# A change to a kernel

A Trainium2 kernel in Tile. Each change is traced through the code before it is run; then its result is given, and at the end why.

## The inputs

From the reference program:

~~~python
D_MODEL = 2048
BATCH = 1
SEQ = 256
DEPTH = 1
MIX_WIDTH = D_MODEL
HEAD_DIM = 128
ATTN_WIDTH = MIX_WIDTH // 2
ATTN_HEADS = ATTN_WIDTH // HEAD_DIM
POOL_WIDTH = MIX_WIDTH - ATTN_WIDTH
POOL_WINDOWS = (2, 4, 8, 16)
POOL_GROUPS = len(POOL_WINDOWS)
POOL_GROUP_WIDTH = POOL_WIDTH // POOL_GROUPS
IN_WIDTH = 3 * ATTN_WIDTH + POOL_WIDTH
MOBA_BLOCK = 256
MOBA_TOPK = 3
Q_CHUNK = 64
REL_BUCKETS = 32
REL_MAX_DIST = 1024
D_FF = 256 * ((8 * D_MODEL // 3 + 255) // 256)
CONV_WIDTH = 3
EPS = 1e-6
NEG = -1e30
kernel_name = 'hybrid_moba_pool_convffn'
_drawn_inputs = setup_inputs
def setup_inputs(seed: int = 0) -> dict:
    key = jax.random.key(seed)
    ks = jax.random.split(key, 16)
    f32 = jnp.float32
    nrm = lambda k, shape, s: jax.random.normal(k, shape, f32) * s
    return {
        'x': nrm(ks[0], (BATCH, SEQ, D_MODEL), 1.0),
        'attn_norm_g': 1.0 + nrm(ks[1], (DEPTH, D_MODEL), 0.02),
        'w_in': nrm(ks[2], (DEPTH, D_MODEL, IN_WIDTH), D_MODEL ** -0.5),
        'q_norm_g': 1.0 + nrm(ks[3], (DEPTH, HEAD_DIM), 0.02),
        'k_norm_g': 1.0 + nrm(ks[4], (DEPTH, HEAD_DIM), 0.02),
        'rel_bias': nrm(ks[5], (ATTN_HEADS, REL_BUCKETS), 0.5),
        'pool_w': nrm(ks[6], (DEPTH, POOL_GROUPS, POOL_GROUP_WIDTH, POOL_GROUP_WIDTH), POOL_GROUP_WIDTH ** -0.5),
        'pool_scale': 1.0 + nrm(ks[7], (DEPTH, POOL_WIDTH), 0.1),
        'w_out': nrm(ks[8], (DEPTH, MIX_WIDTH, D_MODEL), MIX_WIDTH ** -0.5),
        'ffn_norm_g': 1.0 + nrm(ks[9], (DEPTH, D_MODEL), 0.02),
        'w_up': nrm(ks[10], (DEPTH, D_MODEL, 2 * D_FF), D_MODEL ** -0.5),
        'conv_w': nrm(ks[11], (DEPTH, CONV_WIDTH, 2 * D_FF), CONV_WIDTH ** -0.5),
        'conv_b': nrm(ks[12], (DEPTH, 2 * D_FF), 0.01),
        'w_down': nrm(ks[13], (DEPTH, D_FF, D_MODEL), D_FF ** -0.5),
    }
def setup_inputs(seed=0):
    import zlib
    import numpy as np
    out = dict(_drawn_inputs(seed))
    spreads = {}
    factors = {'attn_norm_g': 4.403, 'q_norm_g': 8.0, 'k_norm_g': 8.0, 'ffn_norm_g': 4.177, 'conv_b': 8.0}
    for name, (base, spread) in spreads.items():
        noise = np.random.default_rng([zlib.crc32(name.encode()), seed]).standard_normal(out[name].shape)
        drawn = base * np.exp(spread * noise) if base else spread * noise
        out[name] = __import__('jax').numpy.asarray(drawn.astype(out[name].dtype))
    for name, factor in factors.items():
        out[name] = (out[name] * factor).astype(out[name].dtype)
    return out
~~~

## The kernel

This version passes the check below.

~~~python
from contextlib import ExitStack
import numpy as np
import concourse.bass as bass
import concourse.tile as tile
from concourse import mybir
from concourse._compat import with_exitstack
F32 = mybir.dt.float32
F32R = mybir.dt.float32r
AF = mybir.ActivationFunctionType
OP = mybir.AluOpType
AX = mybir.AxisListType
P = 128
D = 2048
S = 256
NT = S // P
HD = 128
NH = 8
KT = D // P
DFF = 5632
NF = DFF // P
WINDOWS = (2, 4, 8, 16)
EPS = 1e-6
NEG = -1e30
L = 384
CH = 2048
HALF = CH // 2
AHEAD = 5
FROM = 36
AFTER_DOWN = (97, 145)
RAWS = 4
C_FFN, C_PS, C_QG, C_KG, C_CW, C_CB = 0, 16, 24, 25, 26, 26 + 3 * 2 * NF
NPAR = C_CB + 2 * NF
OK = (0, 4, 12, 8)
WOFF = ((32, 32), (16, 36))
THIRDS = ((0, 8), (8, 16), (16, 22))
SEVEN = 2 * (2 * ((1, 2, 3, 4, 5, 6, 7),),) + (((0, 1, 2, 3, 4), (0, 1, 2, 3)),)
EARLY = (16, 27, 37, 38, 40, 42, 44)
PLACES = ((2, 2.5, 3, 3.5, 4, 4.5, 5, 6, 6.5), (0, 0.5, 1, 1.5, 2, 2.5, 3, 4, 4.5, 5, 6, 6.5), (0, 0.5, 1, 1.5, 2, 2.5, 3, 3.5, 4))
def out_order(blocks, pools):
    a, b, *rest = blocks
    return [a[0], a[1], pools[0], b[0], pools[1], b[1], *a[2:], *b[2:]] + [h for c in rest for h in c]
def down_order(size, sevens):
    return [*sevens, *(j for j in range(size) if j not in sevens)]
def plan():
    rows = [(k, i) for i, k in enumerate(24 * ["tok"] + 25 * ["feat"])]
    makes, t = list(EARLY), 0
    for (g0, g1), sevens, places in zip(THIRDS, SEVEN, PLACES):
        c = rows[-1][1] + 1
        makes += [len(rows) + 4 * int(p) + (5 if p % 1 else 2) for p in places]
        rows += [("feat", c + i) for i in range(4 * (g1 - g0))]
        c = rows[-1][1] + 1
        for nb in range(2):
            for i, j in enumerate(down_order(g1 - g0, sevens[nb])):
                seven = j in sevens[nb]
                if seven:
                    rows.append(("sum", t))
                    t += 1
                rows.append(("rest" if seven else "tok", c + nb * (g1 - g0) + i))
    assert len(makes) == t, (len(makes), t)
    return rows, makes
def bucket(n):
    if n < 16:
        return n
    k = 0
    while n ** 16 >= 16 ** 16 * 64 ** (k + 1):
        k += 1
    return min(16 + k, 31)
@with_exitstack
def layer(ctx: ExitStack, tc: tile.TileContext, xT, wts, mix, par, rel_d, ident_d, icnt_d, out):
    nc = tc.nc
    ctx.enter_context(tc.manual_schedule())
    keep = ctx.enter_context(tc.tile_pool(name="keep", bufs=1))
    wpool = ctx.enter_context(tc.tile_pool(name="wpool", bufs=3))
    mm = ctx.enter_context(tc.tile_pool(name="mm", bufs=2, space=bass.MemoryType.PSUM))
    sm = ctx.enter_context(tc.tile_pool(name="sm", bufs=2, space=bass.MemoryType.PSUM))
    dram = ctx.enter_context(tc.tile_pool(name="dram", bufs=1, space=bass.MemoryType.DRAM))
    ectx = ExitStack()
    early = ectx.enter_context(tc.tile_pool(name="early", bufs=1))
    def acc(name):
        return mm.tile([P, 2, 512], F32, name=name, tag="acc")
    def aux(name):
        return mm.tile([P, 512], F32, name=name, tag="aux", bufs=2)
    def small(name):
        return sm.tile([P, 512], F32, name=name, tag="small")
    pv = keep.tile([P, NPAR], F32, name="pv")
    def col(c):
        return pv[:, c:c + 1]
    raws, wparts = {}, {}
    rows, makes = plan()
    mixed = [dram.tile([P, CH], F32, name=f"mixed{i}", tag=f"mixed{i}") for i in range(len(makes))]
    order = [r for c in range(len(rows)) for r in [c] + [("make", i) for i, m in enumerate(makes) if m == c]][4:]
    def width(c):
        return 1536 if rows[c][0] == "rest" else CH
    late, free, place = {}, [f"raw{i}" for i in range(RAWS)], {}
    def raw_tile(c):
        tag = place[c] = free.pop(0)
        pool = wpool if tag != f"raw{RAWS}" else late["pool"]
        return pool.tile([P, CH], F32, name="raw", tag=tag, bufs=1)
    def load(c, lo=0, n=None, queue=None):
        if c not in raws:
            raws[c] = raw_tile(c)
        if isinstance(c, tuple):
            src, n = mix[c[1]], CH
        else:
            kind, i = rows[c]
            src, n = (mixed if kind == "sum" else wts)[i], n or width(c)
        s = slice(lo, lo + n)
        (queue or nc.sync).dma_start(raws[c][:, s], src[:, s])
    def split_piece(c, lo, n):
        if c not in wparts:
            wparts[c] = high_tile(c), low_tile(c)
        wh, wl = (w[:, lo:lo + n] for w in wparts[c])
        w = raws[c][:, lo:lo + n]
        nc.scalar.activation(wh, w, AF.Copy)
        nc.vector.tensor_tensor(wl, w, wh.bitcast(F32), op=OP.subtract)
    def high_tile(c):
        o = WOFF[rows[c][0] == "feat"][0]
        return wpool.tile([P, CH + 64], F32R, name="wh", tag="wh", bufs=4)[:, o:o + CH]
    def low_tile(c):
        o = WOFF[rows[c][0] == "feat"][1]
        return wpool.tile([P, CH + 64], F32R, name="wl", tag="wl")[:, o:o + CH]
    def split_half(u):
        split_piece(u // 2, (u % 2) * HALF, HALF)
        if u % 2:
            release(u // 2)
    def split(c):
        split_piece(c, 0, CH)
        release(c)
    def high(c):
        wparts[c] = w, = (high_tile(c)[:, :width(c)],)
        nc.scalar.activation(w, raws[c][:, :width(c)], AF.Copy)
    def low(c):
        wh, = wparts[c]
        wl = low_tile(c)[:, :width(c)]
        nc.vector.tensor_tensor(wl, raws[c][:, :width(c)], wh.bitcast(F32), op=OP.subtract)
        wparts[c] = wh, wl
        release(c)
    def make(i):
        r = raws.pop(("make", i))
        t3, t2, t4 = (r[:, k * 512:(k + 1) * 512] for k in (0, 2, 3))
        nc.vector.tensor_tensor(r[:, :1024], r[:, :1024], r[:, 512:1536], op=OP.add)
        nc.vector.tensor_tensor(t2, t3, t2, op=OP.add)
        nc.vector.tensor_tensor(t4, t2, t4, op=OP.add)
        nc.sync.dma_start(mixed[i], r)
        later(2, lambda: refill(("make", i)))
    def half(u):
        c, k = where[u]
        parts = wparts.pop(c) if k else wparts[c]
        return tuple(w[:, k * HALF:(k + 1) * HALF] for w in parts)
    def release(c):
        raws.pop(c)
        refill(c)
    def refill(c):
        free.append(place.pop(c))
        load_next()
    def load_next():
        if order:
            c = order.pop(0)
            if not isinstance(c, tuple) and c < KT // 2:
                load_xT(2 * c, 2 * c + 2)
            load(c)
    def val_half(u, ps):
        ks = (u,) if u < KT - 2 else (KT - 2, KT - 1)
        parts = [half(k) for k in ks] if u < KT - 1 else st.pop("val")
        if u == KT - 2:
            st["val"] = parts
        if u == 0:
            (wh, wl), = parts
            for lo, n in FIRST:
                b, ws = lo // 512, slice(lo, lo + n)
                for a, w in ((0, wh), (1, wh), (0, wl)):
                    for t in range(NT):
                        nc.tensor.matmul(ps[b][:, t, lo % 512:lo % 512 + n], xh[:, 0, a, t * P:(t + 1) * P], w[:, ws],
                                         start=(a == 0 and w is wh and lo % 512 == 0), stop=False,
                                         skip_group_check=True)
            return
        for b in (0, 1) if u < KT - 2 else (u - KT + 2,):
            for k, (wh, wl) in zip(ks, parts):
                for t in range(NT):
                    ws, ts = slice(b * 512, (b + 1) * 512), slice(t * P, (t + 1) * P)
                    for n, (a, w) in enumerate(((0, wh), (0, wl), (1, wh))):
                        nc.tensor.matmul(ps[b][:, t, :], xh[:, k, a, ts], w[:, ws], start=False,
                                         stop=(k == KT - 1 and n == 2), skip_group_check=True)
    def tok_half(u, act, k0, ps, first, last):
        wh, wl = half(u)
        for k in range(2):
            for t in range(NT):
                ws, ts = slice(k * 512, (k + 1) * 512), slice(t * P, (t + 1) * P)
                for n, (a, w) in enumerate(((0, wh), (0, wl), (1, wh))):
                    nc.tensor.matmul(ps[:, t, :], act[:, k0 + k, a, ts], w[:, ws],
                                     start=(first and k == 0 and n == 0),
                                     stop=(last and k == 1 and n == 2))
    def feat_mm(ps, wh, wl, act, ks, first, last):
        for n, (ws, k) in enumerate(ks):
            if first == "apart" and n == 0:
                for a in range(2):
                    nc.tensor.matmul(ps[:, a * S:(a + 1) * S], wh[:, ws], act[:, k, a, :],
                                     start=(a == 0), stop=False, skip_group_check=True)
            else:
                nc.tensor.matmul(ps, wh[:, ws], act[:, k, :, :],
                                 start=(bool(first) and n == 0), stop=False, skip_group_check=True)
            nc.tensor.matmul(ps[:, S:], wl[:, ws], act[:, k, 0, :], start=False,
                             stop=(last and n == len(ks) - 1), skip_group_check=True)
    def feat_sum(ps, wh, wl, act, ks, first, last):
        for n, (ws, k) in enumerate(ks):
            for i, (w, a) in enumerate(((wh, 0), (wh, 1), (wl, 0))):
                nc.tensor.matmul(ps, w[:, ws], act[:, k, a, :], start=(first and n == 0 and i == 0),
                                 stop=(last and n == len(ks) - 1 and i == 2))
    def feat_half(u, act, k0, ps, first, last, mm=feat_mm):
        wh, wl = half(u)
        for m in range(2):
            mm(ps[m], wh, wl, act,
               [(slice(k * 256 + m * P, k * 256 + (m + 1) * P), k0 + k) for k in range(4)],
               "apart" if first and m == 0 and rows[where[u][0]][1] in AFTER_DOWN else first, last)
    xh = keep.tile([P, KT, 2, S], F32R, name="xh", tag="h")
    xboth = keep.tile([P, KT + 2 * KT * S], F32, name="xboth", tag="c")
    xin = xboth[:, KT:KT + KT * S].rearrange("p (k t) -> p k t", t=S)
    xsq = xboth[:, KT + KT * S:].rearrange("p (a n) -> p a n", a=4)
    ident = keep.tile([P, P], F32, name="ident")
    ones = keep.tile([P, P], F32, name="ones")
    def load_xT(k0, k1, queue=None):
        c = slice(KT + k0 * S if k0 else 0, KT + k1 * S)
        (queue or nc.sync).dma_start(xboth[:, c], xT[:, c])
    def x_split(k0, k1):
        for k in range(k0, k1):
            g = xboth[:, k:k + 1]
            nc.scalar.activation(xh[:, k, 0, :], xin[:, k, :], AF.Copy, scale=g)
            nc.vector.scalar_tensor_tensor(xh[:, k, 1, :], xin[:, k, :], g,
                                           xh[:, k, 0, :].bitcast(F32), op0=OP.mult, op1=OP.subtract)
    nc.vector.memset(ones, 1.0)
    PAD = 16
    rel = early.tile([NH, 32], F32, name="rel")
    rsb = early.tile([NH, L], F32, name="rsb", tag="e", bufs=3)
    icnt = early.tile([P, 4, 16], F32, name="icnt")
    v = early.tile([P, NT, NH * HD], F32, name="v")
    pa = [early.tile([P, 2, PAD + S], F32, name=f"pa{i}") for i in range(3)]
    for t_ in pa:
        nc.gpsimd.memset(t_[:, :, :PAD], 0.0)
    nc.gpsimd.memset(rsb, NEG)
    ps = small("ps_start")
    for _ in range(8):
        nc.tensor.matmul(ps[:, :P], ones, ones, start=True, stop=True)
    def x_first():
        hi, lo = xh[:, 0, 0, :], xh[:, 0, 1, :]
        nc.vector.tensor_scalar(hi, xin[:, 0, :], xboth[:, :1], None, op0=OP.mult)
        nc.vector.scalar_tensor_tensor(lo, xin[:, 0, :], xboth[:, :1], hi.bitcast(F32), op0=OP.mult, op1=OP.subtract)
    FIRST = ((0, 256), (256, 256), (512, 512))
    nc.scalar.preload_act_table_set("natural_log_exp_and_others")
    load_xT(0, 1)
    for lo, n in FIRST:
        load(0, lo, n)
    load_xT(1, 2, nc.gpsimd)
    load(0, HALF, 512, nc.gpsimd)
    load(0, HALF + 512, 512)
    for k in (2, 3):
        load_xT(k, k + 1)
        load(1, (k % 2) * HALF, HALF)
    load_xT(4, 6)
    load(2, 0, HALF)
    load(2, HALF, HALF)
    load_xT(6, 8)
    load(3)
    x_first()
    for lo, n in FIRST:
        split_piece(0, lo, n)
    x_split(1, 2)
    split_piece(0, HALF, 512)
    split_piece(0, HALF + 512, 512)
    release(0)
    x_split(2, 3)
    split_piece(1, 0, 512)
    split_piece(1, 512, 512)
    for k in range(3, AHEAD):
        x_split(k, k + 1)
        split_half(k)
    band = dram.tile([NH, 32, L], F32, name="band")
    def load_consts():
        nc.sync.dma_start(pv, par)
        nc.sync.dma_start(rel, rel_d)
        nc.sync.dma_start(ident, ident_d)
    def load_late():
        nc.sync.dma_start(icnt, icnt_d)
    def bias_rows():
        nc.gpsimd.tensor_copy(rsb[:, S - 16:S], rel[:, 16:])
        ns = [bucket(n) for n in range(S)]
        for b in range(16, ns[-1] + 1):
            n0 = ns.index(b)
            n1 = n0 + ns.count(b)
            nc.gpsimd.tensor_copy(rsb[:, S - n1:S - n0], rel[:, 31 - b:32 - b].to_broadcast([NH, n1 - n0]))
        nc.gpsimd.dma_start(band, rsb[:, None, :].to_broadcast([NH, 32, L]))
    def bias_tile(h0, queue):
        t = early.tile([P, 4, S], F32, name="T", tag="T")
        for q in range(0, P, 32):
            src = bass.AP(tensor=band.tensor, offset=band.offset + h0 * 32 * L + P - 1 - q,
                          ap=[[L - 1, 32], [32 * L, 4], [1, S]])
            queue.dma_start(t[q:q + 32], src)
        return t
    def rsqrt(dst, t, n, pool, tag):
        s, r = tag if isinstance(tag, tuple) else (pool.tile([P, n], F32, name="rs" + i, tag=tag + i)
                                                   for i in ("_s", "_r"))
        nc.scalar.activation(s, t, AF.Ln)
        nc.scalar.activation(r, s, AF.Exp, scale=-0.5)
        nc.vector.tensor_tensor(s, r, r, op=OP.mult)
        nc.vector.scalar_tensor_tensor(s, s, -0.5, t, op0=OP.mult, op1=OP.mult)
        nc.vector.scalar_tensor_tensor(dst, s, 1.5, r, op0=OP.add, op1=OP.mult)
    def mean_sq(dst, ps):
        nc.vector.tensor_scalar(dst, ps, 1.0 / D, EPS, op0=OP.mult, op1=OP.add)
    def row_scale(dst, sq, pool):
        ps = small("ps_row")
        nc.tensor.matmul(ps[:, :S], ones, sq, start=True, stop=True)
        t = pool.tile([P, S], F32, name="trow", tag="trow")
        mean_sq(t, ps[:, :S])
        rsqrt(dst, t, S, pool, "w")
        return t
    st = {}
    qs = keep.tile([P, 1], F32, name="qs")
    e1 = keep.tile([P, NT], F32, name="e1")
    rrow = keep.tile([P, S], F32, name="rrow", tag="rrow")
    def square(a):
        nc.scalar.activation(xsq[:, a, :], xin[:, 4 * a:4 * a + 4, :], AF.Square)
    def add_squares(a, b, n):
        nc.vector.tensor_tensor(xsq[:, a, :n], xsq[:, a, :n], b, op=OP.add)
    def stats1():
        sq = xsq[:, 0, :S]
        t1 = early.tile([P, NT], F32, name="t1")
        trow = row_scale(rrow, sq, early)
        for t in range(NT):
            nc.vector.tensor_tensor_reduce(sq[:, t * P:(t + 1) * P], trow[:, t * P:(t + 1) * P], ident, 1.0, 0.0,
                                           op0=OP.mult, op1=OP.add, accum_out=t1[:, t:t + 1])
        nc.vector.tensor_scalar(e1, t1, EPS, None, op0=OP.mult)
        nc.vector.scalar_tensor_tensor(qs, col(C_QG), HD ** -0.5, col(C_KG), op0=OP.mult, op1=OP.mult)
    def v_evac(ps, b):
        nc.scalar.activation(v[:, :, b * 512:(b + 1) * 512], ps, AF.Copy)
    def raw_heads(ps, name):
        n = early.tile([P, NT * 4, HD], F32, name=name + "n", tag="hn", bufs=3)
        nc.scalar.activation(n, ps.rearrange("p t (h d) -> p (t h) d", d=HD), AF.Copy)
        return n
    def head_norm(n, name):
        sq = early.tile([P, NT * 4, HD], F32, name="sq", tag="sq")
        nc.scalar.activation(sq, n, AF.Square)
        m = early.tile([P, NT * 4], F32, name="m", tag="m")
        nc.vector.tensor_reduce(m, sq, axis=AX.X, op=OP.add)
        for t in range(NT):
            nc.vector.tensor_scalar(m[:, t * 4:t * 4 + 4], m[:, t * 4:t * 4 + 4], 1.0 / HD,
                                    e1[:, t:t + 1], op0=OP.mult, op1=OP.add)
        r = early.tile([P, NT * 4], F32, name="hr", tag="hr")
        rsqrt(r, m, NT * 4, early, "h")
        nc.vector.tensor_tensor(n, n, r[:, :, None].to_broadcast([P, NT * 4, HD]), op=OP.mult)
        return turn(n.rearrange("p n d -> p (n d)"), name, NT * 4)
    def turn(src, name, n):
        x = early.tile([P, 4, n, 32], F32, name=name + "x", tag="hn" if n == 8 else "ex", bufs=3 if n == 8 else 2)
        nc.vector.transpose(x.rearrange("p j n b -> p n j b"), src.rearrange("p (n j b) -> p n j b", j=4, b=32))
        return x, dram.tile([P, 4 * n * 32], F32, name=name + "d", tag=name + "d")
    def store(xd, queue):
        x, d = xd
        queue.dma_start(d, x.rearrange("p j n b -> p (j n b)"))
    def land(dst, xd, n, queue):
        d = xd[1]
        for j in range(4):
            src = bass.AP(tensor=d.tensor, offset=d.offset + j * n * 32,
                          ap=[[4 * n * 32, 32], [32 * 4 * n * 32, 4], [1, n * 32]])
            queue.dma_start(dst[32 * j:32 * j + 32].rearrange("a i n b -> a i (n b)"), src)
    def head_T(d, name, tag):
        dst = early.tile([P, 4, NT * 4, 32], F32, name=name, tag=tag, bufs=3 if tag == "hn" else 1)
        land(dst, d, NT * 4, nc.gpsimd if tag == "hn" else nc.sync)
        return dst
    def gains(b):
        q = early.tile([P, NT * 4, 4, 32], F32, name="qT", tag="qT")
        nc.scalar.activation(q, st["qT", b].rearrange("p i n b -> p n i b"), AF.Copy, scale=qs)
        st["qT", b] = q.rearrange("p n i b -> p n (i b)")
    hst = {}
    HALVES = ((0, slice(0, P)), (1, slice(P, L)))
    def scores(h, qT, kT, T):
        j = h % 4
        ps = small("ps_s")
        for t, s in HALVES:
            nc.tensor.matmul(ps[:, s], qT[:, 4 * t + j, :], kT[:, :, j:4 * t + j + 1:4, :].rearrange("p i t b -> p t i b"),
                             start=(t == 0), stop=True, skip_group_check=True)
        e = early.tile([P, L], F32, name="e", tag="e", bufs=3)
        mx = early.tile([P, 4], F32, name="mx", tag="mx", bufs=3)
        for t, s in HALVES:
            nc.vector.tensor_tensor_reduce(e[:, s], ps[:, s], T[:, j, (1 - t) * P:], 1.0, NEG, op0=OP.add, op1=OP.max,
                                           accum_out=mx[:, t:t + 1])
        nc.vector.tensor_scalar(mx[:, :2], mx[:, :2], -1.0, None, op0=OP.mult)
        hst[h] = e, mx
        def exps():
            for t, s in HALVES:
                nc.scalar.activation(e[:, s], e[:, s], AF.Exp, bias=mx[:, t:t + 1], accum_out=mx[:, 2 + t:3 + t])
        deferred.append(exps)
    def normalise(h):
        e, mx = hst[h]
        nc.vector.reciprocal(mx[:, 2:4], mx[:, 2:4])
        for t, s in HALVES:
            nc.vector.scalar_tensor_tensor(e[:, s], e[:, s], mx[:, 2 + t:3 + t], rrow[:, :(t + 1) * P],
                                           op0=OP.mult, op1=OP.mult)
    def probs_turn(h):
        hst[h] = turn(hst[h][0], f"e{h}", 3)
    def probs_T(h):
        d = hst[h]
        eT = early.tile([P, 4, 3, 32], F32, name="eT", tag="eT", bufs=3)
        land(eT, d, 3, nc.gpsimd)
        hst[h] = eT
    def head_out(h):
        eT = hst.pop(h)
        ps = aux("ps_av")
        hs = slice(h * HD, (h + 1) * HD)
        nc.tensor.matmul(ps[:, :S], v[:, 0, hs], eT[:, :, :2, :].rearrange("p i c b -> p c i b"),
                         start=True, stop=False, skip_group_check=True)
        nc.tensor.matmul(ps[:, P:S], v[:, 1, hs], eT[:, :, 2, :], start=False, stop=True, skip_group_check=True)
        if "cat" not in st:
            st["cat"] = keep.tile([P, KT, 2, S], F32R, name="cat", tag="c")
        cat = st["cat"]
        nc.scalar.activation(cat[:, h, 0, :], ps[:, :S], AF.Copy)
        nc.vector.tensor_tensor(cat[:, h, 1, :], ps[:, :S], cat[:, h, 0, :].bitcast(F32), op=OP.subtract)
    def add_halves(dst, ps):
        nc.scalar.activation(dst, ps[:, :, S:], AF.Copy)
        while pending:
            pending.pop(0)()
        nc.vector.tensor_tensor(dst, ps[:, :, :S], dst, op=OP.add)
    def pool_window(ps, g):
        s = early.tile([P, 2, S], F32, name="pst", tag=("sq", "hn")[g % 2], bufs=(1, 3)[g % 2])
        add_halves(s, ps)
        nc.vector.tensor_tensor(pa[0][:, :, PAD:], s, rrow[:, None, :].to_broadcast([P, 2, S]), op=OP.mult)
        st["win", g] = s
    def window_sums(g, d, n):
        for _ in range(n):
            if d == WINDOWS[g]:
                return
            i = d.bit_length()
            cur, nxt = pa[0 if d == 1 else 1 + i % 2], pa[1 + (i + 1) % 2]
            nc.vector.tensor_tensor(nxt[:, :, PAD:], cur[:, :, PAD:], cur[:, :, PAD - d:PAD + S - d], op=OP.add)
            d *= 2
    def window_mean(g):
        s = st["win", g]
        cur = pa[1 + WINDOWS[g].bit_length() % 2]
        w = WINDOWS[g]
        nc.vector.tensor_tensor(cur[:, :, PAD:PAD + w], cur[:, :, PAD:PAD + w],
                                icnt[:, g:g + 1, :w].to_broadcast([P, 2, w]), op=OP.mult)
        nc.vector.scalar_tensor_tensor(s, cur[:, :, PAD:], 1.0 / w, pa[0][:, :, PAD:], op0=OP.mult, op1=OP.subtract)
    def pool_mixed(g):
        s = st.pop(("win", g))
        c = slice(8 + 2 * g, 10 + 2 * g)
        nc.scalar.activation(st["cat"][:, c, 0, :], s, AF.Copy)
        nc.vector.tensor_tensor(st["cat"][:, c, 1, :], s, st["cat"][:, c, 0, :].bitcast(F32), op=OP.subtract)
    def pool_half(u, g0):
        wh, wl = half(u)
        cat = st["cat"]
        for i in range(2):
            g = g0 - i
            ps = [(small if i else aux)("ps_pool")[:, :S] for m in range(2)]
            for m in range(2):
                feat_sum(ps[m], wh, wl, cat,
                         [(slice((2 * i + k) * 256 + m * P, (2 * i + k) * 256 + (m + 1) * P), 8 + 2 * g + k)
                          for k in range(2)], True, True)
            st["pool", i] = ps
        for i in range(2):
            g, ps = g0 - i, st.pop(("pool", i))
            parts = [(8 + 2 * g + m, ps[m], col(C_PS + 2 * g + m)) for m in range(2)]
            for k, src, gc in parts:
                nc.scalar.activation(cat[:, k, 0, :], src, AF.Copy, scale=gc)
            for k, src, gc in parts:
                nc.vector.scalar_tensor_tensor(cat[:, k, 1, :], src, gc, cat[:, k, 0, :].bitcast(F32),
                                               op0=OP.mult, op1=OP.subtract)
    steps, hooks, pre, deferred = [], [], {}, []
    hold, splits, now, agenda, firsts, pending = set(), [], [0], {}, {}, []
    where = []
    def later(n, f):
        agenda.setdefault(now[0] + n, []).append(f)
    def tok_block(post):
        box = {}
        for i in range(8):
            def run(u, i=i):
                if i == 0:
                    box["ps"] = acc("ps_tok")
                tok_half(u, xh, 2 * i, box["ps"], i == 0, i == 7)
                if i == 7:
                    post(box["ps"])
            steps.append([run])
    def feat_block(act, ks, post, final=False):
        box, runs = {}, []
        for i, k0 in enumerate(ks):
            def run(u, i=i, k0=k0):
                if i == 0:
                    box["acc"] = None if final else acc("ps_feat")
                    box["ps"] = [small("ps_feat")[:, :S] if final else box["acc"][:, m, :] for m in range(2)]
                feat_half(u, act(), k0, box["ps"], i == 0, i == len(ks) - 1, feat_sum if final else feat_mm)
                if i == len(ks) - 1:
                    post(box["ps"] if final else box["acc"])
            runs.append([run])
        return runs
    def after(u, f):
        hooks.append((u, f))
    XK = (0, 4, 8, 12)
    box_v = []
    for k in range(KT):
        def run(u):
            if u == 0:
                box_v.extend(acc("ps_val") for _ in range(2))
            val_half(u, box_v)
            if u >= KT - 2:
                nm = "kq"[u - KT + 2]
                st[nm, 0] = raw_heads(box_v[u - KT + 2], nm + "0")
        steps.append([run])
    for nm in "kq":
        tok_block(lambda ps, nm=nm: st.__setitem__((nm, 1), raw_heads(ps, nm + "1")))
    for b in range(2):
        tok_block(lambda ps, b=b: v_evac(ps, b))
    for g in (3, 2, 1, 0):
        steps += feat_block(lambda: xh, XK, lambda ps, g=g: pool_window(ps, g))
        e = len(steps)
        if g:
            after(e, lambda g=g: window_sums(g, 1, 2))
            after(e + 1, lambda g=g: (window_sums(g, 4, 2), window_mean(g)))
            after(e + 2, lambda g=g: pool_mixed(g))
        else:
            after(e, lambda g=g: (window_sums(g, 1, 1), window_mean(g)))
            after(e + 1, lambda g=g: deferred.append(lambda: pool_mixed(g)))
    for u in range(AHEAD, 8):
        pre[u - AHEAD] = lambda u=u: x_split(u, u + 1)
    for k in range(8, KT, 2):
        pre[k - 4] = lambda k=k: x_split(k, k + 2)
    for a in range(4):
        after(3 * a + 3, lambda a=a: square(a))
    after(7, lambda: add_squares(0, xsq[:, 1, :], 4 * S))
    after(13, lambda: add_squares(2, xsq[:, 3, :], 4 * S))
    after(14, lambda: add_squares(0, xsq[:, 2, :], 4 * S))
    after(15, lambda: (add_squares(0, xsq[:, 0, 2 * S:], 2 * S), add_squares(0, xsq[:, 0, S:2 * S], S)))
    after(2, load_consts)
    after(17, stats1)
    after(15, load_late)
    after(17, bias_rows)
    after(23, lambda: st.__setitem__(("T", 0), bias_tile(0, nc.gpsimd)))
    for b in range(2):
        for nm, u0, u1 in (("k", (19, 26)[b], (23, 41)[b]), ("q", (22, 36)[b], (26, 39)[b])):
            after(u0, lambda nm=nm, b=b: (st.__setitem__((nm, b), head_norm(st[nm, b], f"{nm}{b}")),
                                          store(st[nm, b], nc.gpsimd)))
            after(u1, lambda nm=nm, b=b: st.__setitem__(
                (nm + "T", b), head_T(st[nm, b], nm + "T", "kT" if nm == "k" else "hn")))
        after((31, 47)[b], lambda b=b: gains(b))
        for j in range(4):
            h = 4 * b + j
            u, ul, uo = ((32, 35, 40), (40, 44, 48), (48, 52, 55), (55, 59, 63))[h // 2]
            after(uo, lambda h=h: head_out(h))
            after(u, lambda h=h, b=b: scores(h, st["qT", b], st["kT", b], st["T", b]))
            after(u + 1, lambda h=h: (normalise(h), probs_turn(h), store(hst[h], nc.gpsimd)))
            after(ul, lambda h=h: probs_T(h))
        if b == 0:
            after(41, lambda: st.__setitem__(("T", 1), bias_tile(4, nc.sync)))
    def open_late():
        ectx.close()
        pool = ctx.enter_context(tc.tile_pool(name="late", bufs=1))
        late["pool"] = pool
        late["prow"] = pool.tile([P, 8], F32, name="prow", tag="prow")
        late["qrow"] = pool.tile([32, 3, 8], F32, name="qrow", tag="qrow")
        late["x2f"] = [block("x2f").rearrange("p (k t) -> p k t", t=S) for _ in range(4)]
        for k0, k1 in ((0, 2), (2, 4), (4, 8), (8, 12), (12, KT)):
            nc.sync.dma_start(x2_tiles(k0, k1), xT[:, KT + k0 * S:KT + k1 * S].rearrange("p (k t) -> p k t", t=S))
        late["sq"] = pool.tile([P, 2, S], F32, name="sq2", tag="y1")
        new_u()
        free.append(f"raw{RAWS}")
        load_next()
    def new_u():
        late["u"] = late["pool"].tile([P, 2, 2 + S], F32, name="u", tag="u")
        nc.gpsimd.memset(late["u"][:, :, :2], 0.0)
    def x2_tiles(k0, k1):
        return late["x2f"][k0 // 4][:, k0 % 4:k0 % 4 + k1 - k0, :]
    def scratch(name):
        return late["pool"].tile([P, 2, S], F32, name=name, tag="fs", bufs=2)
    def block(name, dt=F32):
        return late["pool"].tile([P, 1024], dt, name=name, tag="sums", bufs=6)
    def residual(ps, g):
        x2, s = x2_tiles(2 * g, 2 * g + 2), scratch("fs")
        add_halves(s, ps)
        nc.vector.tensor_tensor(x2, s, x2, op=OP.add)
        if g == 0:
            nc.scalar.activation(late["sq"], x2, AF.Square)
            return
        s = late["pool"].tile([P, 2, S], F32, name="xs", tag="y0")
        nc.scalar.activation(s, x2, AF.Square)
        nc.vector.tensor_tensor(late["sq"], late["sq"], s, op=OP.add)
    def x2_split(g):
        if "h" not in late:
            late["h"] = keep.tile([P, KT, 2, S], F32R, name="x2h", tag="h")
        x2, dst = x2_tiles(2 * g, 2 * g + 2), late["h"]
        for i in range(2):
            nc.scalar.activation(dst[:, 2 * g + i, 0, :], x2[:, i, :], AF.Copy, scale=col(C_FFN + 2 * g + i))
        for i in range(2):
            nc.vector.scalar_tensor_tensor(dst[:, 2 * g + i, 1, :], x2[:, i, :], col(C_FFN + 2 * g + i),
                                           dst[:, 2 * g + i, 0, :].bitcast(F32), op0=OP.mult, op1=OP.subtract)
    def x2_turn(q):
        if q == 0:
            late["x2"] = late["pool"].tile([P, NT, D], F32, name="x2")
        x = block("x2x").rearrange("p (n j b) -> p n j b", n=8, j=4)
        nc.vector.transpose(x.rearrange("p n j b -> p j n b"),
                            x2_tiles(4 * q, 4 * q + 4).rearrange("p j (n b) -> p j n b", b=32))
        d = dram.tile([P, 1024], F32, name="x2d", tag="x2d", bufs=2)
        nc.gpsimd.dma_start(d, x.rearrange("p n j b -> p (n j b)"))
        for i in range(4):
            for t in range(NT):
                dst = late["x2"][32 * i:32 * i + 32, t, q * 512:(q + 1) * 512]
                nc.gpsimd.dma_start(dst.rearrange("c (j f) -> c j f", j=4),
                                    bass.AP(tensor=d.tensor, offset=d.offset + t * 512 + i * 128,
                                            ap=[[1024, 32], [32 * 1024, 4], [1, 128]]))
    def sums2():
        sq, pool = late["sq"], late["pool"]
        x, r, q = sq[:, 1, :], late["prow"], late["qrow"]
        nc.vector.transpose(x, sq[:, 0, :])
        nc.vector.tensor_reduce(r, x.rearrange("p (j b) -> p j b", b=32), axis=AX.X, op=OP.add)
        for i in range(3):
            nc.vector.tensor_copy(q[:, i, :], r[32 * i + 32:32 * i + 64])
        nc.vector.tensor_tensor(q[:, 0, :], q[:, 0, :], q[:, 1, :], op=OP.add)
        nc.vector.tensor_tensor(q[:, 2, :], q[:, 2, :], r[:32], op=OP.add)
        nc.vector.tensor_tensor(q[:, 0, :], q[:, 0, :], q[:, 2, :], op=OP.add)
        d = dram.tile([32, 8], F32, name="row_d", tag="row_d")
        nc.gpsimd.dma_start(d, q[:, 0, :])
        late["row"] = pool.tile([P, 2, S], F32, name="row", tag="y0")[:, 0, :]
        nc.gpsimd.dma_start(late["row"], bass.AP(tensor=d.tensor, offset=d.offset, ap=[[0, P], [1, S]]))
    def stats2():
        late["rrow"] = keep.tile([P, S], F32, name="rrow2", tag="rrow")
        a, b = scratch("rs0"), scratch("rs1")
        t = a[:, 0, :]
        mean_sq(t.rearrange("p (j a) -> p a j", a=32), late["row"].rearrange("p (a j) -> p a j", j=8))
        rsqrt(late["rrow"], t, S, late["pool"], (a[:, 1, :], b[:, 0, :]))
    o0 = len(steps)
    outs = []
    for g in range(D // 256):
        def post(ps, g=g):
            residual(ps, g)
            if g == D // 256 - 1:
                sq = late["sq"]
                nc.vector.tensor_tensor(sq[:, 0, :], sq[:, 0, :], sq[:, 1, :], op=OP.add)
                sums2()
                x2_split(g)
        outs.append(feat_block(lambda: st["cat"], OK, post))
    pools = [[lambda u, g=g: pool_half(u, g)] for g in (3, 1)]
    steps += out_order(outs, pools)
    for g in range(D // 256 - 1):
        after(steps.index(outs[g][-1]) + (3 if g == 0 else 1), lambda g=g: x2_split(g))
    after(o0 + 4, open_late)
    def conv_in(ps):
        s = scratch("fs")
        add_halves(s, ps)
        nc.vector.tensor_tensor(late["u"][:, :, 2:], s, late["rrow"][:, None, :].to_broadcast([P, 2, S]), op=OP.mult)
    def conv(f0_, which, apart=None):
        u = late["u"]
        y = late["pool"].tile([P, 2, S], F32, name="y", tag=f"y{which}")
        z = [scratch("z") for _ in range(2)]
        def half_of(m):
            f = f0_ + m
            cw = [col(C_CW + i * 2 * NF + f) for i in range(3)]
            nc.scalar.activation(y[:, m, :], u[:, m, 2:], AF.Identity, scale=cw[2], bias=col(C_CB + f))
            for i in range(2):
                nc.scalar.activation(z[i][:, m, :], u[:, m, 1 - i:1 - i + S], AF.Copy, scale=cw[1 - i])
        half_of(0)
        later(apart, lambda: half_of(1)) if apart else half_of(1)
        return y, z
    def taps(y, z):
        for t in z:
            nc.vector.tensor_tensor(y, y, t, op=OP.add)
        return y
    def gate(ps, g):
        if g == 0:
            stats2()
        elif any(g == g0 for g0, _ in THIRDS):
            new_u()
        conv_in(ps)
        def rest(parts):
            y = late["gate"] = taps(*parts)
            pending.append(lambda: nc.scalar.activation(y, y, AF.Silu))
            if any(g + 1 == g1 for _, g1 in THIRDS):
                pending.pop()()
        def start():
            parts = conv(2 * g, 0)
            later(2, lambda: rest(parts))
        deferred.append(start)
    def value(ps, g, j, seven, end, late_sums):
        conv_in(ps)
        def join(y):
            if j == 0:
                late["hid"] = keep.tile([P, KT, 2, S], F32R, name="hid", tag="c")
            hid, ks = late["hid"], slice(2 * j, 2 * j + 2)
            nc.vector.tensor_tensor(y, y, late["gate"], op=OP.mult)
            high_part = lambda: nc.scalar.activation(hid[:, ks, 0, :], y, AF.Copy)
            later(1, high_part) if end else pending.append(high_part)
            later(2, lambda: rest2(y, hid, ks))
        def rest(parts):
            y = taps(*parts)
            later(1, lambda: join(y)) if end else join(y)
        def start():
            parts = conv(NF + 2 * g, 1, 1 if end else None)
            later(3 if end else 2, lambda: rest(parts))
        deferred.append(start)
        def rest2(y, hid, ks):
            nc.vector.tensor_tensor(hid[:, ks, 1, :], y, hid[:, ks, 0, :].bitcast(F32), op=OP.subtract)
            if seven and end:
                later(1, lambda: left_sums(y, j, 1, 2))
            elif seven:
                left_sums(y, j, *((2, 2) if late_sums else (None, None)))
    def left_sums(y, j, n_high, n_low):
        s = y.rearrange("p a (b n) -> p (a b) n", n=P)
        if j == 7:
            pair = [late["pool"].tile([P, n], F32R, name="sums7", tag=tag)[:, :512] for n, tag in ((516, "u"), (512, "y0"))]
        else:
            parts = block("sums", F32R)
            pair = [parts[:, :512], parts[:, 512:]]
        late["S", j] = pair = [t.rearrange("p (b n) -> p b n", n=P) for t in pair]
        for out_, a, b, op in ((3, 3, 1, OP.subtract), (1, 0, 1, OP.subtract), (0, 3, 0, OP.add), (2, 2, 0, OP.subtract)):
            nc.vector.tensor_tensor(s[:, out_, :], s[:, a, :], s[:, b, :], op=op)
        high_part = lambda: nc.scalar.activation(pair[0], s, AF.Copy)
        low_part = lambda: nc.vector.tensor_tensor(pair[1], s, pair[0].bitcast(F32), op=OP.subtract)
        if n_high:
            later(n_high, high_part)
            later(n_low, low_part)
        else:
            pending.append(high_part)
            firsts.setdefault(now[0] + 4, []).append(low_part)
    def product(ps, left, right, first, last):
        (ah, al), (wh, wl) = left, right
        for n, (a, w) in enumerate(((ah, wh), (ah, wl), (al, wh))):
            nc.tensor.matmul(ps, a, w, start=(first and n == 0), stop=(last and n == 2), skip_group_check=True)
    def quarters(c):
        return [tuple(w[:, i * 512:(i + 1) * 512] for w in wparts[c]) for i in range(wparts[c][0].shape[1] // 512)]
    def seven_mixed(u, j, run, first):
        c = where[u][0]
        t3, t1, t2, t4 = quarters(c)
        del wparts[c]
        s2, s3, _, s1 = (tuple(t[:, i, :] for t in late["S", j]) for i in range(4))
        a22 = tuple(late["hid"][:, 2 * j + 1, a, P:] for a in range(2))
        p1, p5, p6, p7 = run["p"]
        product(p6, s2, t2, first, False)
        product(p7, s3, t3, first, False)
        product(run["c"][1][0], a22, t4, (1, 0) in run["left"], False)
        product(p5, s1, t1, first, False)
    def seven_rest(u, j, run, first, last):
        c = where[u][0]
        b11, b22, b21 = quarters(c)
        del wparts[c]
        a11, a12 = (tuple(late["hid"][:, 2 * j + k, a, :P] for a in range(2)) for k in range(2))
        s4 = tuple(t[:, 2, :] for t in late["S", j])
        c0 = run["c"][0]
        product(run["p"][0], a11, b11, first, last)
        product(c0[0], a12, b21, (0, 0) in run["left"], False)
        product(c0[1], s4, b22, (0, 1) in run["left"], False)
        run["left"] &= {(1, 1)}
        if last:
            a = scratch("sa").rearrange("p a n -> p (a n)")
            nc.scalar.activation(a, run["p"][0], AF.Copy)
            deferred.append(lambda: seven_sums(run, a))
    def seven_sums(run, a):
        x2, c = late["x2"], run["x2"]
        _, p5, p6, p7 = run.pop("p")
        adds = [lambda: nc.vector.tensor_tensor(c(0, 0), a, c(0, 0), op=OP.add),
                lambda: nc.vector.tensor_tensor(c(0, 1), c(0, 1), b, op=OP.subtract),
                lambda: nc.vector.tensor_tensor(c(1, 0), d, c(1, 0), op=OP.add),
                lambda: nc.vector.tensor_tensor(c(1, 1), c(1, 1), d, op=OP.subtract)]
        if run["n"]:
            b = scratch("sb")
        else:
            b = late["pool"].tile([P, 2, S], F32, name="sb", tag="y1")
        b = b.rearrange("p a n -> p (a n)")
        nc.vector.tensor_tensor(b, a, p6, op=OP.subtract)
        if run["n"]:
            adds.pop(0)()
        d = scratch("sd").rearrange("p a n -> p (a n)")
        nc.vector.tensor_tensor(d, b, p7, op=OP.add)
        second = x2[:, :, run["n"] + 512:run["n"] + 1024]
        nc.vector.tensor_tensor(second, second, p5[:, None, :].to_broadcast([P, 2, 512]), op=OP.subtract)
        for i, f in enumerate(adds):
            f() if run["end"] else later((2 if run["n"] else 4) + 2 * min(i, 2), f)
    def eight_products(u, j, run, fresh, last, final):
        hid = late["hid"]
        parts = [half(u), half(u + 1)]
        for t in range(NT):
            for b in range(2):
                cuts, c = [(run["c"][t][b], 0, 512, (t, b) in fresh)], run["c"][t][b]
                if final and t and b:
                    cuts = [(c[:, :256], 0, 256, (t, b) in fresh), (run["spare"][:, :256], 256, 256, True)]
                for ps, lo, m, new in cuts:
                    w = slice(b * 512 + lo, b * 512 + lo + m)
                    for i, (wh, wl) in enumerate(parts):
                        act = tuple(hid[:, 2 * j + i, a, t * P:(t + 1) * P] for a in range(2))
                        product(ps, act, (wh[:, w], wl[:, w]), new and i == 0, last and i == 1)
                    if final and t and not lo:
                        run["done"](t, b * 512, 512)
                    if lo:
                        x2 = late["x2"][:, t, run["n"] + 768:run["n"] + 1024]
                        nc.vector.tensor_tensor(x2, ps, x2, op=OP.add)
                        nc.sync.dma_start(out[:, t, run["n"] + 768:run["n"] + 1024], x2)
            if last and not (final and t):
                run["done"](t, 0, 1024)
            while splits:
                splits.pop()()
    for n, ((g0, g1), sevens) in enumerate(zip(THIRDS, SEVEN)):
        ups = []
        for g in range(g0, g1):
            ups.append(feat_block(lambda: late["h"], XK, lambda ps, g=g: gate(ps, g)))
            ups.append(feat_block(lambda: late["h"], XK,
                                  lambda ps, g=g, j=g - g0, sevens=sevens, left=g1 - 1 - g: value(ps, g, j, any(j in s for s in sevens), left == 0, left == 1)))
        u0 = len(steps)
        steps += [h for b in ups for h in b]
        if n == 0:
            for q in range(4):
                after(u0 + 2 + 3 * q, lambda q=q: x2_turn(q))
        for nb in range(2):
            run = {"n": nb * 1024, "end": n == 2 and nb == 1}
            def done(t, lo, m, run=run, n=n, nb=nb):
                x2 = late["x2"][:, t, run["n"] + lo:run["n"] + lo + m]
                c = run["c"][t]
                if m == 1024:
                    parts = [(c[b], x2[:, b * 512:(b + 1) * 512]) for b in range(2)]
                else:
                    parts = [(c[lo // 512], x2)]
                for b, (ps, x) in enumerate(parts):
                    add = lambda ps=ps, x=x: nc.vector.tensor_tensor(x, ps, x, op=OP.add)
                    later(3, add) if not nb and t and b else add()
                if n == 2:
                    k = min(m, 768 - lo) if nb and t else m
                    store = lambda: nc.sync.dma_start(out[:, t, run["n"] + lo:run["n"] + lo + k], x2[:, :k])
                    store() if nb else later(9, store)
            run["done"] = done
            run["x2"] = lambda t, b, run=run: late["x2"][:, t, run["n"] + b * 512:run["n"] + (b + 1) * 512]
            fresh0 = {(t, b) for t in range(NT) for b in range(2)}
            js = down_order(g1 - g0, sevens[nb])
            for j in js:
                def chunk(u, j=j, nb=nb, run=run, sevens=sevens[nb], js=js, fresh0=fresh0, end=n == 2 and nb == 1):
                    if j == js[0]:
                        run["left"] = set(fresh0)
                        pair = [acc("ps_down") for _ in range(2)]
                        ones_ = [[f("ps_down") for f in (aux, small)] for _ in range(2)]
                        twos = [[t[:, b, :] for b in range(2)] for t in pair]
                        if nb:
                            (p6, p7), (p5, p1), (c10, c00), (c01, c11) = twos + ones_
                            run["c"] = [[c00, c01], [c10, c11]]
                        else:
                            run["c"], ((p6, p7), (p5, p1)) = ones_, twos
                        run["p"] = p1, p5, p6, p7
                        run["spare"] = twos[0][0]
                    if j in sevens:
                        seven_mixed(u, j, run, j == sevens[0])
                    else:
                        eight_products(u, j, run, run["left"], j == js[-1], end and j == js[-1])
                        run["left"] = set()
                if j == js[-1]:
                    hold.add(len(steps))
                steps.append([chunk])
                steps.append([lambda u, j=j, run=run, sevens=sevens[nb]: j in sevens and
                              seven_rest(u, j, run, j == sevens[0], j == sevens[-1])])
    for u, f in hooks:
        steps[u].append(f)
    n = len(steps)
    assert n == 2 * wts.shape[0], (n, wts.shape)
    starts = {}
    for c, (kind, i) in enumerate(rows):
        for k in range(1 if kind in ("sum", "rest") else 2):
            where.append((c, k))
        starts[len(where) - k - 1] = c
    assert n == len(where), (n, len(where))
    for u in range(n):
        if u in pre:
            pre[u]()
        if u + AHEAD < 8:
            split_half(u + AHEAD)
        elif u in starts:
            c, now[0] = starts[u] + 2, u
            for f in firsts.pop(u, ()):
                f()
            if c < FROM:
                split(c)
            if FROM - 1 <= c < len(rows) - 1:
                high(c + 1)
            if FROM <= c < len(rows):
                splits.append(lambda c=c: low(c))
                if u not in hold:
                    splits.pop()()
            for i, m in enumerate(makes):
                if m == c:
                    make(i)
            for f in agenda.pop(u, ()):
                f()
        while deferred:
            deferred.pop(0)()
        steps[u][0](u)
        for f in steps[u][1:]:
            f()
def turned(a):
    return a.reshape(-1, 4, 4, 4, 32).transpose(0, 1, 3, 2, 4).reshape(-1, D)
def chunks(w_in, pool_w, w_out, w_up, w_down):
    def tok(w, c0):
        return [w[k:k + 256, c0:c0 + 512].reshape(2, P, 512).transpose(1, 0, 2).reshape(P, HALF)
                for k in range(0, D, 256)]
    mix = []
    def pair(w, k, c0, seven):
        b11, b12, b21, b22 = (w[(k + i) * P:(k + i + 1) * P, c0 + j * 512:c0 + (j + 1) * 512]
                              for i in range(2) for j in range(2))
        if seven:
            mix.append(np.concatenate([b22, b12, b11, b21], axis=1))
            return [np.concatenate([b11, b22], axis=1), np.concatenate([b21, np.zeros_like(b21)], axis=1)]
        return [np.concatenate([b11, b12], axis=1), np.concatenate([b21, b22], axis=1)]
    def feat(w, c0, ks):
        return [w[k * P:(k + 4) * P, c0:c0 + 256].reshape(4, P, 256).transpose(1, 0, 2).reshape(P, HALF) for k in ks]
    XK = (0, 4, 8, 12)
    out = [np.concatenate([w_in[k:k + P, 1024:1536], w_in[k:k + P, :512]], axis=1) for k in range(0, D, P)]
    for c0 in (1536, 512, 2048, 2560):
        out += tok(w_in, c0)
    pw = feat(pool_w[::-1].reshape(4 * 256, 256), 0, (0, 4))
    for g in (3, 2, 1, 0):
        out += feat(w_in, 3072 + 256 * g, XK)
    out += out_order([feat(w_out, 256 * g, OK) for g in range(D // 256)], pw)
    w_down = turned(w_down)
    for (g0, g1), sevens in zip(THIRDS, SEVEN):
        for g in range(g0, g1):
            out += feat(w_up, 256 * g, XK) + feat(w_up, DFF + 256 * g, XK)
        for nb in range(2):
            for j in down_order(g1 - g0, sevens[nb]):
                out += pair(w_down, 2 * (g0 + j), 1024 * nb, j in sevens[nb])
    return np.stack([np.concatenate(out[i:i + 2], axis=1) for i in range(0, len(out), 2)]), np.stack(mix)
def kernel(x, attn_norm_g, w_in, q_norm_g, k_norm_g, rel_bias, pool_w, pool_scale,
           w_out, ffn_norm_g, w_up, conv_w, conv_b, w_down):
    import concourse.bacc as bacc
    from concourse.bass_utils import run_bass_kernel_spmd
    x, w_in, pool_w, w_out, w_up, w_down = (np.asarray(a)[0] for a in (x, w_in, pool_w, w_out, w_up, w_down))
    def cols(a):
        a = np.asarray(a)[0]
        return a.reshape(-1, P).T
    par = np.concatenate([cols(ffn_norm_g), cols(pool_scale), cols(q_norm_g),
                          cols(k_norm_g), cols(conv_w), cols(conv_b)], axis=1)
    icnt = np.ones((P, 4, 16), np.float32)
    for g, w in enumerate(WINDOWS):
        icnt[:, g, :w] = np.float32(w) / (np.arange(w) + 1).astype(np.float32)
    wts, mix = chunks(w_in, pool_w, w_out, w_up, w_down)
    arrays = {
        "xT": np.concatenate([cols(attn_norm_g), x.T.reshape(KT, P, S).transpose(1, 0, 2).reshape(P, KT * S)], axis=1),
        "wts": wts,
        "mix": mix,
        "par": par,
        "rel": np.asarray(rel_bias)[:, ::-1],
        "ident": np.eye(P, dtype=np.float32),
        "icnt": icnt,
    }
    arrays = {f"in_{k}": np.ascontiguousarray(a) for k, a in arrays.items()}
    nc = bacc.Bacc("TRN2", target_bir_lowering=False, num_devices=1, dynamic_dma_scratch_size=8192)
    args = [nc.dram_tensor(k, a.shape, mybir.dt.from_np(a.dtype), kind="ExternalInput").ap()
            for k, a in arrays.items()]
    out = nc.dram_tensor("out", (P, NT, D), F32, kind="ExternalOutput").ap()
    with tile.TileContext(nc) as tc:
        layer(tc, *args, out)
    r = run_bass_kernel_spmd(nc, [arrays], core_ids=[0])
    return np.ascontiguousarray(turned(r.results[0]["out"].transpose(1, 0, 2))).reshape(1, S, D)
~~~

## The check

Each version is built for the chip and then run in the instruction-level simulator with its race detector on. The run must end, and the outputs must be finite and agree with the reference within bounds. A version can fail by a data race, a semaphore race, a deadlock, NaN or inf, wrong values, a read of memory that it has not written, or a refusal by the build. The simulator fills memory that was never written with NaN and refuses most reads of bytes that still belong to an earlier tile. Tile gives a tile its slot at its first write; tiles of one tag take their slots in the order in which the code first writes them, while other ready work may be reordered; a deadlock over slots is found when the kernel is built. The race detector takes semaphore waits and drains, with what follows from them, as order. Queue order serves between TensorE's matmuls and transposes, except in the row-tile case below; on another engine it does not order a compute instruction's write after an earlier compute instruction's read, whatever the distance. It also counts as data races, when nothing orders them, two engines on one PSUM bank and 32-partition quadrant, reads included; two matmuls from different row tiles of one tiling mode into one bank and quadrant; and two Pool instructions in which different Q7 cores both read or both write the same 16 partitions, the cores being counted from each operand's start partition. A wait on an engine's compute instruction covers its earlier compute instructions. Most reads of SBUF or PSUM bytes last written under another tensor's name are refused, padding included.

## Change 1, to the kernel above

~~~diff
--- before.py
+++ after.py
@@ -33,9 +33,9 @@
 OK = (0, 4, 12, 8)
 WOFF = ((32, 32), (16, 36))
 THIRDS = ((0, 8), (8, 16), (16, 22))
-SEVEN = 2 * (2 * ((1, 2, 3, 4, 5, 6, 7),),) + (((0, 1, 2, 3, 4), (0, 1, 2, 3)),)
+SEVEN = 2 * (2 * ((1, 2, 3, 4, 5, 6, 7),),) + (2 * ((0, 1, 2, 3, 4),),)
 EARLY = (16, 27, 37, 38, 40, 42, 44)
-PLACES = ((2, 2.5, 3, 3.5, 4, 4.5, 5, 6, 6.5), (0, 0.5, 1, 1.5, 2, 2.5, 3, 4, 4.5, 5, 6, 6.5), (0, 0.5, 1, 1.5, 2, 2.5, 3, 3.5, 4))
+PLACES = ((2, 2.5, 3, 3.5, 4, 4.5, 5, 6, 6.5), (0, 0.5, 1, 1.5, 2, 2.5, 3, 4, 4.5, 5, 6, 6.5), (0, 0.5, 1, 1.5, 2, 2.5, 3, 3.5, 4, 4.5))
 def out_order(blocks, pools):
     a, b, *rest = blocks
     return [a[0], a[1], pools[0], b[0], pools[1], b[1], *a[2:], *b[2:]] + [h for c in rest for h in c]
@@ -749,10 +749,11 @@
     def seven_sums(run, a):
         x2, c = late["x2"], run["x2"]
         _, p5, p6, p7 = run.pop("p")
-        adds = [lambda: nc.vector.tensor_tensor(c(0, 0), a, c(0, 0), op=OP.add),
-                lambda: nc.vector.tensor_tensor(c(0, 1), c(0, 1), b, op=OP.subtract),
-                lambda: nc.vector.tensor_tensor(c(1, 0), d, c(1, 0), op=OP.add),
-                lambda: nc.vector.tensor_tensor(c(1, 1), c(1, 1), d, op=OP.subtract)]
+        engine = nc.gpsimd if run["end"] else nc.vector
+        adds = [lambda: engine.tensor_tensor(c(0, 0), a, c(0, 0), op=OP.add),
+                lambda: engine.tensor_tensor(c(0, 1), c(0, 1), b, op=OP.subtract),
+                lambda: engine.tensor_tensor(c(1, 0), d, c(1, 0), op=OP.add),
+                lambda: engine.tensor_tensor(c(1, 1), c(1, 1), d, op=OP.subtract)]
         if run["n"]:
             b = scratch("sb")
         else:
@@ -781,7 +782,7 @@
                         act = tuple(hid[:, 2 * j + i, a, t * P:(t + 1) * P] for a in range(2))
                         product(ps, act, (wh[:, w], wl[:, w]), new and i == 0, last and i == 1)
                     if final and t and not lo:
-                        run["done"](t, b * 512, 512)
+                        run["done"](t, b * 512, 256 if b and new else 512)
                     if lo:
                         x2 = late["x2"][:, t, run["n"] + 768:run["n"] + 1024]
                         nc.vector.tensor_tensor(x2, ps, x2, op=OP.add)
@@ -809,7 +810,7 @@
                 if m == 1024:
                     parts = [(c[b], x2[:, b * 512:(b + 1) * 512]) for b in range(2)]
                 else:
-                    parts = [(c[lo // 512], x2)]
+                    parts = [(c[lo // 512][:, :m], x2)]
                 for b, (ps, x) in enumerate(parts):
                     add = lambda ps=ps, x=x: nc.vector.tensor_tensor(x, ps, x, op=OP.add)
                     later(3, add) if not nb and t and b else add()
~~~

### Trace

1. The hunks, in order.
 - `SEVEN`: in the last third, nb=1 goes from (0,1,2,3) to (0,1,2,3,4). This touches rows, `mix`, `mixed`, the lifetime of `late["S", 4]`, and the chunk for j=4.
 - `PLACES`: a tenth place, 4.5, in the last third. This adds one make and one raw load.
 - `seven_sums`: the four x2 adds go to `nc.gpsimd` when `run["end"]`. Buffers are x2 and the scratch tag "fs".
 - `eight_products`: `done` gets 256 columns when `b and new`.
 - `done`: the PSUM operand is cut to `[:, :m]`.

2. Counts. Sums are 14 + 14 + 5 + 5 = 38. Makes are 7 early + 9 + 12 + 10 = 38, so `assert len(makes) == t` holds. `chunks` appends one `mix` block per seven pair in the same order, so t=37 is j=4 of nb=1. `pair` returns two halves either way, so `wts.shape[0]` is unchanged. A "sum" row and a "rest" row each give one `where` entry, two together, as one "tok" row did. The assertions on n therefore hold, and the wts-index constants `AFTER_DOWN` do not move.

3. Does the new make have its raw in time, and does its refill fire? Let B be the first row of the last third, with 24 feat rows. Place 4.5 gives B + 16 + 5 = B+21, three rows before the down rows. The first third has 6.5, giving B+29 of 32, also three before the end, with 3.5, 4, 4.5 in sequence as well. `order` puts the load right after row B+21. `make` runs at c = B+21, where u starts row B+19; `later(2, ...)` lands on the start of row B+20, a feat row, so the agenda entry is popped and the slot refilled.

4. Is `mixed[37]` read after its write? Its sum row is B+24+11+8 = B+43, and about five raws are in flight, so its load is traced many rows after the store at B+21. The tile dependency on that DRAM tile then orders load after store.

5. Does any agenda entry land on a u that is not a start? Let u5 be the nb=0 chunk of j=5. Its deferred `seven_sums` schedules +4, +6, +8, +8; `done` schedules +3 and +9. nb=1 begins at u5+2, and rows +2 to +9 are sum and rest rows, all starts. The new rows +10 and +11 are starts too. End adds are run at once by `f() if run["end"]`. Nothing is dropped.

6. Is `late["S", 4]` still there? `seven` for j=4 was already true through nb=0, so the pair is made. Tag "sums" has 6 slots; the last third allocates j=0..4, five of them, with no later allocation, and the "u"/"y0" pair exists only for j=7. `seven_mixed` and `seven_rest` read it by name while it holds its slot.

7. Accumulation for nb=1, js = 0,1,2,3,4,5. At j=0 `left` has all four; `seven_mixed` starts c10, p6, p7, p5; `seven_rest` starts p1, c00, c01, then `run["left"] &= {(1, 1)}`. At j=2 nothing starts anew. At j=4 p1 stops, a is copied out, and `seven_sums` is deferred. At j=5 `eight_products` has fresh {(1,1)}. Formerly j=4 had opened c11; now the final chunk opens it itself.

8. Suspicion: does the final chunk read columns of c11 that this run never wrote? At t=1, b=1 the cuts are `c[:, :256]` with new True and `spare[:, :256]`. Columns 256 to 511 of c11 stay unwritten. The first cut calls `done(1, 512, 256 if b and new else 512)`, with `new` from that cut, True, so m=256. In `done` x2 is columns 1536..1791 and the operand is `c[1][:, :256]`: shapes agree. k = min(256, 768-512) = 256. The second cut adds spare to 1792..2047 and stores it. At b=0, m=512, k=512. All of t=1 is written exactly once, and the unread columns remain unread.

9. Is `spare` free? It is `twos[0][0]`, the p6 bank in nb=1. `seven_sums` is deferred in the step before and runs before `steps[u][0](u)` of j=5, so `b = a - p6` is traced ahead of the spare matmul; tile makes the matmul wait for that read. The spare matmul is start=True, and by the Trainium skill's PSUM page that clears only bits of its own bank and quadrants; c11 is in the small tile's bank, and p7 is in another. No open group shares the p6 bank.

10. The Pool operands. All four adds take x2 slices and a, b, d, all SBUF F32 [P, 512]; p5, p6, p7 stay in the vector instructions. The skill's PSUM page forbids GpSimd any PSUM operand; none is given here. fp32 add and subtract of two SBUF tensors is ordinary elementwise work. `tensor_tensor` is a normal Pool operation.

11. Slots and order in `seven_sums` with n=1024. sa and sb fill the two "fs" slots; sd needs sa's slot. `adds.pop(0)()`, the last use of a, is traced before `d` is written, so d's vector write waits on Pool's read of a and no cycle arises. nb=0's scratches end by u5+8, before sa at u5+11. The closures see b and d bound before they are called.

12. Races on x2. Vector `second -= p5` covers columns 1536..2047 of both t; Pool then does c01, c10, c11. After that vector `done` and the spare add touch the same columns. These are cross-engine RAW and WAW pairs on one tile, tracked by access history, and get waits. The four Pool adds write disjoint slices. Every operand starts at partition 0, so each Q7 core keeps to its own 16 partitions, which matches the skill's GPSIMD page on native slices; the in-place read and write are by one instruction.

13. Values. The last chunk now matches the form of nb=0 in this third: five seven pairs, then one eight pair with only (1,1) fresh. The corrections to c01, c10, c11 are unchanged in sign. One more pair goes through the seven-product scheme, as happens seven times in the other thirds, with high and low parts kept, so rounding should stay of the same order.

14. Weighing. No fault was met. The riskiest access is the read of the half-written c11 bank, closed by `256 if b and new else 512` together with `[:, :m]`; next is Pool's use of a before sd, closed by `adds.pop(0)()`. The forecast is that the version passes, with a small remainder for rounding bounds.

Verdict before the run: it passes the check (chance of passing: 88 in 100).

### Result

The version passed the check. It also gave the right result on a Trainium2 chip.

## Why change 1 passed

A near version read memory that it had not written, or went out of bounds:

~~~text
RuntimeError: Attempt to read data for psum tensor ps_down_8420 (id: 124) accessed memory that's potentially conflicting with
  - ps_down_8201 (line 84, id: 118)
~~~

From that version to this one:

~~~diff
--- before.py
+++ after.py
@@ -783,5 +783,5 @@
                         product(ps, act, (wh[:, w], wl[:, w]), new and i == 0, last and i == 1)
                     if final and t and not lo:
-                        run["done"](t, b * 512, 512)
+                        run["done"](t, b * 512, 256 if b and new else 512)
                     if lo:
                         x2 = late["x2"][:, t, run["n"] + 768:run["n"] + 1024]
@@ -811,5 +811,5 @@
                     parts = [(c[b], x2[:, b * 512:(b + 1) * 512]) for b in range(2)]
                 else:
-                    parts = [(c[lo // 512], x2)]
+                    parts = [(c[lo // 512][:, :m], x2)]
                 for b, (ps, x) in enumerate(parts):
                     add = lambda ps=ps, x=x: nc.vector.tensor_tensor(x, ps, x, op=OP.add)
~~~

The easiest place to break was bank c11, `run["c"][1][1]`, in the last chunk. With j=4 now in the seven scheme, no `eight_products` precedes j=5 in nb=1, and the sevens never write c11. The final chunk must open it, and it writes only `c[:, :256]`. Columns 256 to 511 go to `run["spare"]`, which is added to x2 on its own. An add over all 512 columns would therefore read half a bank that this tile never wrote.

`256 if b and new else 512` and `c[lo // 512][:, :m]` stop that read at the written half. x2 columns 1536 to 1791 come from c11 and 1792 to 2047 from spare.

The near version differs only there: it calls `done` with 512 and reads the full `c[lo // 512]`. Its message refuses a read of `ps_down_8420` because the bytes may still belong to `ps_down_8201`. Line 84 is the return of `small`, so the earlier tile had a "small" slot. In nb=1 the "small" tiles are c00 and c11, and only c11 is read where it was not written, so `ps_down_8420` is c11.

In the kernel before the change, j=4 went through `eight_products` and wrote all 512 columns first, so `new` was False at j=5 and the wide read was good. The rule, that most reads of bytes last written under another tile's name are refused, comes from the check and the message.

The trace in hindsight. The forecast was right. Step 8 decided it: it asked whether unwritten columns of c11 are read, and closed the question with the width 256 and the slice. Step 7 supplied the reason, that j=4 had formerly opened c11. The recounts agree: 38 sums and 38 makes, the tenth make at B+21, its sum row at B+43, and x2 columns 1536 to 1791. No step rested on left-out lines. The pass settles the rounding doubt of steps 13 and 14 for the tested inputs. It also shows the four Pool adds raise no race in the simulator; the right result on the chip is one run of them.

To carry over. When a change removes an accumulation that used to be the first to write a PSUM bank, find the new first writer and compare the columns it writes with those the evacuating add reads.
